# A change to a kernel

A Trainium2 kernel in raw Bass. Each change is traced through the code before it is run; then its result is given, and at the end why.

## The inputs

From the reference program:

~~~python
D_MODEL = 1024
BATCH = 1
SEQ = 512
DEPTH = 2
GRID_W = 64
CTX_LEN = 256
HEAD_DIM = 64
NA_HEADS = 4
NA_WIN_R = 8
NA_WIN_C = 16
ML_HEADS = 4
ML_CONV = 3
ML_CHUNK = 128
MLA_HEADS = 8
MLA_NOPE = 64
MLA_ROPE = 32
MLA_V = 64
Q_LORA = 384
KV_LORA = 256
NA_W = NA_HEADS * HEAD_DIM
ML_W = ML_HEADS * HEAD_DIM
MLA_W = MLA_HEADS * MLA_V
D_MIX = NA_W + ML_W + MLA_W
D_FF = -(-8 * D_MODEL // (3 * 256)) * 256
ROPE_BASE = 10000.0
EPS = 1e-6
Q_BLOCK = 128
NA_SCALE = HEAD_DIM ** -0.5
MLA_SCALE = (MLA_NOPE + MLA_ROPE) ** -0.5
IN_SPLITS = (NA_W, NA_W, NA_W, ML_W, ML_W, ML_W, ML_W, 4 * ML_HEADS, Q_LORA, KV_LORA, MLA_ROPE)
IN_OFFSETS = tuple(sum(IN_SPLITS[:i + 1]) for i in range(len(IN_SPLITS) - 1))
D_IN = sum(IN_SPLITS)
kernel_name = 'hybrid_na_mlstm_mla_dit_block'
_drawn_inputs = setup_inputs
def setup_inputs(seed: int = 0) -> dict:
    key = jax.random.key(seed)
    ks = jax.random.split(key, 24)
    D = D_MODEL
    def nrm(k, shape, s):
        return jax.random.normal(k, shape, jnp.float32) * s
    lin = jnp.linspace(3.0, 6.0, ML_HEADS, dtype=jnp.float32)
    zer = jnp.zeros((ML_HEADS,), jnp.float32)
    gate_base = jnp.concatenate([zer, lin, zer, lin])[None, :]
    return {
        'x': nrm(ks[0], (BATCH, SEQ, D), 1.0),
        'c': nrm(ks[1], (BATCH, D), 1.0),
        'ctx': nrm(ks[2], (BATCH, CTX_LEN, D), 1.0),
        'c_ctx': nrm(ks[3], (D,), 1.0),
        'w_mod': nrm(ks[4], (DEPTH, D, 6 * D), 0.5 * D ** -0.5),
        'b_mod': nrm(ks[5], (DEPTH, 6 * D), 0.02),
        'g_mix': 1.0 + nrm(ks[6], (DEPTH, D), 0.05),
        'g_ffn': 1.0 + nrm(ks[7], (DEPTH, D), 0.05),
        'w_in': nrm(ks[8], (DEPTH, D, D_IN), D ** -0.5),
        'b_gate': gate_base + nrm(ks[9], (DEPTH, 4 * ML_HEADS), 0.1),
        'na_qk_gain': 1.0 + nrm(ks[10], (DEPTH, 2, HEAD_DIM), 0.05),
        'na_rpb': nrm(ks[11], (DEPTH, NA_HEADS, 2 * NA_WIN_R - 1, 2 * NA_WIN_C - 1), 0.2),
        'ml_conv_w': nrm(ks[12], (DEPTH, ML_CONV, 2 * ML_W), ML_CONV ** -0.5),
        'ml_conv_b': nrm(ks[13], (DEPTH, 2 * ML_W), 0.02),
        'ml_head_gain': 1.0 + nrm(ks[14], (DEPTH, ML_HEADS, HEAD_DIM), 0.05),
        'mla_gq': 1.0 + nrm(ks[15], (DEPTH, Q_LORA), 0.05),
        'mla_gkv': 1.0 + nrm(ks[16], (DEPTH, KV_LORA), 0.05),
        'w_uq': nrm(ks[17], (DEPTH, Q_LORA, MLA_HEADS * (MLA_NOPE + MLA_ROPE)), Q_LORA ** -0.5),
        'w_ukv': nrm(ks[18], (DEPTH, KV_LORA, MLA_HEADS * (MLA_NOPE + MLA_V)), KV_LORA ** -0.5),
        'mla_qk_gain': 1.0 + nrm(ks[19], (DEPTH, 2, MLA_NOPE + MLA_ROPE), 0.05),
        'w_out': nrm(ks[20], (DEPTH, D_MIX, D), D_MIX ** -0.5),
        'w_ffn_in': nrm(ks[21], (DEPTH, D, 2 * D_FF), D ** -0.5),
        'w_ffn_out': nrm(ks[22], (DEPTH, D_FF, D), D_FF ** -0.5),
    }
def setup_inputs(seed=0):
    import zlib
    import numpy as np
    out = dict(_drawn_inputs(seed))
    spreads = {}
    factors = {'g_mix': 6.633,
     'na_qk_gain': 8.0,
     'na_rpb': 8.0,
     'ml_conv_b': 36.826,
     'ml_head_gain': 8.0,
     'mla_gq': 8.0,
     'mla_gkv': 8.0,
     'mla_qk_gain': 8.0}
    for name, (base, spread) in spreads.items():
        noise = np.random.default_rng([zlib.crc32(name.encode()), seed]).standard_normal(out[name].shape)
        drawn = base * np.exp(spread * noise) if base else spread * noise
        out[name] = __import__('jax').numpy.asarray(drawn.astype(out[name].dtype))
    for name, factor in factors.items():
        out[name] = (out[name] * factor).astype(out[name].dtype)
    return out
~~~

## The kernel

This version passes the check below. Parts that the changes do not touch are left out, as marked.

~~~python
import concourse.bass as bass
from concourse import mybir
from contextlib import ExitStack
import numpy as np
D_MODEL, SEQ, CTX_LEN, DEPTH = 1024, 512, 256, 2
TOK = CTX_LEN + SEQ
GRID_W, HEAD_DIM = 64, 64
NA_HEADS, NA_WIN_R, NA_WIN_C = 4, 8, 16
ML_HEADS, ML_CHUNK = 4, 128
MLA_HEADS, NOPE, ROPE, V_DIM = 8, 64, 32, 64
QK_DIM = NOPE + ROPE
Q_LORA, KV_LORA = 384, 256
# ... lines 13 to 15 left out
P = 128
KT = D_MODEL // P
TT = TOK // P
CT = CTX_LEN // P
# ... lines 20 to 25 left out
NA_VX = ((2, 3), (6, 7), (7, 8), (4, 5))
NA_TILES = TT + NA_X
NA_VAT = tuple(P * t for t in range(TT)) + tuple(CTX_LEN + 64 + P * t for t in range(NA_X))
# ... lines 29 to 36 stand in the diff
FF_GROUPS = (8, 8, 6)
assert sum(FF_GROUPS) * P == D_FF
FF_IN, FF_OUT = [], []
# ... lines 40 to 49 left out
MOD_GATE = 12
# ... lines 51 to 64 left out
def psum_pair(ps, n):
    return ps[:, 1024 * n + 256:1024 * n + 1024]
def build(nc, x_t, c_t, w_mod, w_stream, cols, rpb, c_f32, c_rope, c_gate, c_dir, out):
# ... lines 68 to 70 left out
    with es:
        def sb(name, shape, dt=fp32, stack=es):
            return stack.enter_context(nc.sbuf_tensor(name, shape, dt))
        def sem(name):
            return es.enter_context(nc.semaphore(name))
# ... lines 76 to 79 left out
        psum = es.enter_context(nc.psum_tensor("psum", [P, 8 * 512], fp32))
        def bank(n):
            return psum[:, 512 * n:512 * n + 512]
# ... lines 83 to 97 left out
        def norm_scope(a):
            d = dict(sq=a("n_sq", [P, 2, TOK]), t=a("n_t", [P, 2, TOK]))
            d["wm0"] = a("wm0", [P, HEAD_SLOTS, KT, 512])
            a("bias_front", [P, 2560])
            d["r"] = a("n_r", [P, TOK])
            return d
        def ring_scope(a):
# ... lines 105 to 112 stand in the diff
            with ExitStack() as s:
                d["vt"] = sb("navt", [P, 2, TOK], fp32, s)
            with ExitStack() as s:
# ... lines 116 to 122 left out
                d["ks"] = sb("naks", [P, 2, TOK], fp32, s)
            d.update(p=a("nap", [P, 3, 512]), rb=a("narpb", [P, 4 * NA_HEADS * NDR]))
            a("na_gap", [P, 368])
# ... lines 126 to 132 stand in the diff
            with ExitStack() as s:
                d["sel2"] = sb("mlsel2", [36, 4 * P], fp32, s)
            d.update(st=a("mlst", [P, 2, TT - 1, 2, 65]), zero=a("mlzero", [P, 65]),
# ... lines 136 to 146 left out
        def ma_scope(a):
            d = dict(cqhi=a("cqhi", [P, 3, TOK], fp32r), cqlo=a("cqlo", [P, 3, TOK], fp32r),
                     ckhi=a("ckhi", [P, 2, TOK], fp32r), cklo=a("cklo", [P, 2, TOK], fp32r),
                     sqk=a("masqk", [P, TOK]), sqq=a("masqq", [P, TOK]), kr=a("krraw", [P, TOK]),
                     qhi=a("maqhi", [P, 2, TOK], fp32r), qlo=a("maqlo", [P, 2, TOK], fp32r),
# ... lines 152 to 159 left out
        RNG, NRM, NA, ML, MA, FF = (scope(f) for f in (ring_scope, norm_scope, na_scope, ml_scope, ma_scope, ff_scope))
# ... lines 161 to 194 left out
        w_used = sem("w_used")
        pe_phase, act_phase, dve_phase = sem("pe_phase"), sem("act_phase"), sem("dve_phase")
        act_chain, dve_chain = sem("act_chain"), sem("dve_chain")
        mod_c, mod_row, mod_tr, mod_add = (sem(x) for x in ("mod_halves", "mod_rows", "mod_turned", "mod_added"))
# ... lines 199 to 209 left out
        sq2, rs2 = sem("head_squares"), sem("head_rsqrt")
        nak_x, nav_x, nav_t, nav_lo = (sem(x) for x in ("na_keys_x", "na_values_out", "na_values_turned", "na_values_lo"))
        bias_ps, bias_ev, o_ps = sem("bias_ps"), sem("bias_ev"), sem("o_ps")
        ml_t, ml_a, ml_d = sem("ml_tensor"), sem("ml_scalar"), sem("ml_vector")
# ... lines 214 to 232 left out
        def u0(l, off):
            return l * UNITS + off
# ... lines 235 to 238 left out
        def ranges(full):
            return [(CTX_LEN, TOK), (0, CTX_LEN)] if full else [(CTX_LEN, TOK)]
# ... lines 241 to 272 left out
        def NAQK(l, pr, part):
            return 3 * (2 * l + pr) + ("q", "kx", "kc").index(part) + 1
        NAK_PARTS = (("kx", slice(CTX_LEN, TOK)), ("kc", slice(0, CTX_LEN)))
        SMALLS = {(k, l): 16 * (2 * l + n) for l in range(DEPTH) for k, n in (("na", 1), ("ml", 2))}
        CHUNKS = (list(range(TT)), list(range(CT))[::-1] + list(range(CT, TT))[::-1])
        def OPS(l, part):
            return 10 * l + (0, 6)[part] + 1
        def counts(names):
# ... lines 281 to 287 stand in the diff
        def ml_each(before, at, behind):
            return before + [x for i in range(MLU) for x in at(i)] + behind
# ... lines 290 to 303 left out
        D_ = counts(lambda full: ml_each(
            ["gates", "cv0", "ck0", "rows", "c", "kw0"],
# ... lines 306 to 450 left out
        def _(pool):
            def lo(u, q, first=False):
                pool.wait_ge(hi_done, u + 1)
                if not first:
                    pool.wait_ge(w_used, u - 1)
# ... lines 456 to 464 left out
        def _(act):
# ... lines 466 to 471 left out
            def hi(u, q, first=False):
                if isinstance(u, int):
                    act.wait_ge(raw_full[q % RAW], 16 * (u // RAW + 1))
                if not first:
                    act.wait_ge(w_used, u - 1)
                A(whi[:, q % 2, :], raw[:, q % RAW, :], ACT.Copy).then_inc(hi_done, 1)
            def his(upto):
                while hi_next[0] < min(upto, DEPTH * UNITS):
                    hi(hi_next[0], hi_next[0], first=hi_next[0] < 2)
                    hi_next[0] += 1
            def barrier(next_unit):
                his(next_unit + 2)
                nph[0] += 1
                act.drain().then_inc(act_phase, 1)
                act.wait_ge(pe_phase, nph[0])
                act.wait_ge(dve_phase, nph[0])
# ... lines 488 to 496 left out
            def mod_row_of(l, n, src):
# ... lines 498 to 501 left out
                A(mrow[:, 256 * (e % 2):256 * (e % 2) + 256], src, ACT.Copy).then_inc(mod_row, 1)
            def square_of(l, which, full, k):
                n0, q0 = 16 * l + 8 * which, 0 if full else CTX_LEN
                if k >= 2:
                    act.wait_ge(sq_used, n0 + k - 1)
                A(norm_bufs(l, which)[0][:, k % 2, q0:], xres[:, k, q0:], ACT.Square).then_inc(sq_done, 1)
            def norm_phase(l, which, full):
                exp_ln_table()
                n0 = 16 * l + 8 * which
                q0 = 0 if full else CTX_LEN
# ... lines 512 to 514 left out
                for k in range(KT if l == 0 or which else 0):
                    if l == 0 and which == 0:
                        act.wait_ge(xin[k], 16)
                    if which:
                        his(u0(l, MA_OUT) + k // 2 + 3)
# ... lines 520 to 522 left out
                rsqrt_of(NRM["r"][:, q0:], psum_pair(psum, 3)[:, q0:], 1.0 / D_MODEL).then_inc(r_done, 1)
# ... lines 524 to 526 left out
                if l == 0 and which == 0:
                    act.wait_ge(dirm_read, 1)
                    head_rows(0, 1)
                    his(1)
                    head_rows(2, 3)
                    his(2)
                for k in range(KT):
# ... lines 534 to 536 left out
                    rr = ranges(full)
                    for r0, r1 in rr:
                        ins = A(hhi[:, k, r0:r1], tb[:, k % 2, r0:r1], ACT.Identity,
# ... lines 540 to 548 stand in the diff
                      bank(f).rearrange("p (r g c) -> p r g c", g=8, c=8), ACT.Copy).then_inc(nav_x, 1)
                for f in range(2):
                    A(NA["vt"][:, f, 0:CTX_LEN], bank(2 + f)[:, 0:CTX_LEN], ACT.Copy).then_inc(nav_x, 1)
# ... lines 552 to 555 left out
                for n in range(5):
                    nt = min(2, NA_TILES - 2 * n)
                    if n == 3:
                        his(u + 2)
                    act.wait_ge(nav_t, 5 * l + n + 1)
                    A(NA["vhi"][:, 2 * n:2 * n + nt, :], turned_values(n)[:, 0:256 * nt].rearrange("p (t n) -> p t n", t=nt),
                      ACT.Copy).then_inc(ev_a, 1)
                his(u + 2)
                if l == 0:
                    for n in range(MOD_HEAD + 1, MOD_GATE - 2):
                        mod_row_of(0, n, gate_bank("chunk"))
                act.wait_ge(w_used, u + 1)
                A(NA["sq"][:, q0:], psum_pair(psum, 2)[:, q0:], ACT.Square).then_inc(sq2, 1)
                if l == 0:
                    mod_row_of(0, MOD_GATE - 2, gate_bank("chunk"))
                his(u + 3)
                act.wait_ge(ev_ps, NAQK(l, 0, "q"))
                rsqrt_of(NA["r"][:, q0:], psum_pair(psum, 0 if l else 1)[:, q0:], 1.0 / HEAD_DIM).then_inc(rs2, 1)
                if l == 0:
                    mod_row_of(0, MOD_GATE - 1, gate_bank("chunk"))
                act.wait_ge(nak_x, 2 * l + 1)
                act.wait_ge(bias_ev, BIAS(l + 1, 0))
                A(NA["ks"][:, 0, CTX_LEN:], psum_pair(psum, 3)[:, CTX_LEN:], ACT.Square).then_inc(sq2, 1)
                act.wait_ge(w_used, u + 2)
                A(NA["ks"][:, 0, 0:CTX_LEN], psum_pair(psum, 3)[:, 0:CTX_LEN], ACT.Square).then_inc(sq2, 1)
                for part, cs in NAK_PARTS:
                    act.wait_ge(ev_ps, NAQK(l, 0, part))
# ... lines 583 to 589 stand in the diff
                act.wait_ge(nak_x, 2 * l + pr + 1)
                A(NA["ks"][:, 0, CTX_LEN:], psum_pair(psum, 3)[:, CTX_LEN:], ACT.Square).then_inc(sq2, 1)
                act.wait_ge(ev_ps, NAQK(l, pr, "q"))
                rsqrt_of(NA["r"][:, q0:], psum_pair(psum, 0)[:, q0:], 1.0 / HEAD_DIM).then_inc(rs2, 1)
                act.wait_ge(w_used, u + 2)
                A(NA["ks"][:, 0, 0:CTX_LEN], psum_pair(psum, 3)[:, 0:CTX_LEN], ACT.Square).then_inc(sq2, 1)
                for part, cs in NAK_PARTS:
# ... lines 597 to 602 stand in the diff
                    nk = 256 if kind == "c" else 512
                    act.wait_ge(s_nmx, s + 1)
                    if s >= 3:
# ... lines 606 to 609 left out
                def scale_of(s, b, kind, t, a):
# ... lines 611 to 613 left out
                    A(p, p, ACT.Copy, scale=stat[:, s % 2, 6:7]).then_inc(s_sc, 1)
                def hi_of(s, b, kind, t, a):
# ... lines 616 to 619 left out
                    A(NA["pthi"][:, b % 2, 0:nk, P * a:P * a + P],
                      bank(3 + s % 2)[:, 0:nk * P].rearrange("p (k q) -> p k q", q=P), ACT.Copy).then_inc(pt_hi, 1)
                for n, st in enumerate(steps):
# ... lines 623 to 627 left out
            def ml_act(l, full):
                rows, tm, e, va, kt = ML["rows"], ML["tm"], ML["e"], ML["va"], ML["kt"]
                q0 = 0 if full else CTX_LEN
                small(ML["mask"][:, :], c_gate)
                his(u0(l, ML_G) + 3)
                act.wait_ge(ml_d, D_(l, "gates"))
# ... lines 634 to 636 left out
                def mod_rows(upto):
                    while l == 0 and nmod[0] < upto:
                        n = nmod[0]
                        mod_row_of(0, n, bank(5)[:, 0:256])
                        nmod[0] += 1
                nmod = [MOD_GATE]
                mod_rows(MOD_GATE + 1)
                his(u0(l, ML_QK) + 3)
                act.wait_ge(ml_d, D_(l, "cv0"))
                A(ML["qk0"][:, 0, :], ML["qk0"][:, 0, :], ACT.Silu).then_inc(ml_a, 1)
                mod_rows(MOD_GATE + 2)
                his(u0(l, ML_QK) + 4)
                act.wait_ge(ml_d, D_(l, "ck0"))
# ... lines 650 to 660 stand in the diff
                    A(va[:, 2 * i:2 * i + 2, :, 0:64],
                      bank((6, 7, 4)[i]).rearrange("p (t h d) -> p t h d", t=2, h=4), ACT.Copy).then_inc(ml_a, 1)
                def keys_of(pr, name, banks):
                    act.wait_ge(ml_t, T_(l, name))
                    A(kt[:, 0:4, P * pr:P * pr + P], banks[0].rearrange("p (t n) -> p t n", t=4), ACT.Copy, scale=HEAD_DIM ** -0.5)
# ... lines 666 to 674 stand in the diff
                act.wait_ge(ml_t, T_(l, "tm"))
                for g in range(2):
                    v = bank(g)[:, 0:432].rearrange("p (c q r) -> p c q r", c=3, q=4)
# ... lines 678 to 684 stand in the diff
                A(ML["dec"][:, :, :], bank(0)[:, 0:24].rearrange("p (x c) -> p x c", x=4), ACT.Copy).then_inc(ml_a, 1)
                def weights(i):
                    h, cs = ml_unit(l, i)
                    for d in range(2):
# ... lines 689 to 691 left out
                        for n, c in enumerate(cs):
# ... lines 693 to 695 left out
                def square(h):
                    act.wait_ge(ml_d, D_(l, f"hs{h}"))
                    if h:
                        act.wait_ge(ml_d, D_(l, f"ss{h - 1}"))
                    c0 = 0 if full else CT
                    A(ML["sq"][:, c0:, :], ML["hsum"][:, h % 2, c0:, :], ACT.Square).then_inc(ml_a, 1)
                def root(h):
                    act.wait_ge(ml_d, D_(l, f"ss{h}"))
                    c0 = 0 if full else CT
                    rsqrt_of(ML["ssq"][:, c0:], ML["ssq"][:, c0:], 1.0 / HEAD_DIM).then_inc(ml_a, 1)
                def keep(j):
                    u = u0(l, MA_CKV) + j
                    act.wait_ge(w_used, u + 1)
                    src, _, _, p0 = latent_input(j, full)
# ... lines 710 to 720 stand in the diff
                        his(u0(l, ML_QK1) + 4)
                        act.wait_ge(ml_d, D_(l, "cq1"))
                        A(ML["qk1"][:, 0, :], ML["qk1"][:, 0, :], ACT.Silu).then_inc(ml_a, 1)
                        act.wait_ge(ml_d, D_(l, "ck1"))
                        A(ML["qk1"][:, 1, :], ML["qk1"][:, 1, :], ACT.Silu).then_inc(ml_a, 1)
# ... lines 726 to 734 left out
                    if i == 7:
                        act.wait_ge(ml_a, A_(l, "raw_q0"))
                        A(MA["kr"][:, q0:], ML["raw"][:, 2, q0:], ACT.Square).then_inc(ml_a, 1)
# ... lines 738 to 744 left out
                A(MA["sqk"][:, q0:], ML["raw"][:, 3, q0:], ACT.Square).then_inc(ml_a, 1)
                A(MA["sqq"][:, q0:], ML["raw2"][:, 0, q0:], ACT.Square).then_inc(ml_a, 1)
                rsqrt_of(MA["r"][:, 1, :], psum_pair(psum, 3), 1.0 / KV_LORA).then_inc(ml_a, 1)
                act.wait_ge(ml_t, T_(l, "nq2"))
                rsqrt_of(MA["r"][:, 0, q0:], psum_pair(psum, 1)[:, q0:], 1.0 / Q_LORA).then_inc(ml_a, 1)
                for j, name in enumerate(MAJ):
                    act.wait_ge(ml_d, D_(l, f"t_{name}"))
                    src, hi_, _, p0 = latent_input(j, full)
                    A(hi_[:, p0:], src[:, p0:], ACT.Copy).then_inc(ml_a, 1)
                u = u0(l, MA_KR)
                act.wait_ge(w_used, u + 1)
                A(ML["raw2"][64:128, 1, :], psum_pair(psum, 3)[64:128, :], ACT.Copy).then_inc(ml_a, 1)
# ... lines 757 to 759 left out
            def latent_act(l, full):
# ... lines 761 to 779 left out
                def v_hi(t):
# ... lines 781 to 783 left out
                    A(v_heads(hhi, t, 1), v[:, :, 1, :], ACT.Copy).then_inc(ma_v, 1)
# ... lines 785 to 807 left out
                def k_round(h):
                    act.wait_ge(k_t, G(h) + 1)
                    A(MA["khi"][0:96, h % 2, :], rk[0:96, :], ACT.Copy).then_inc(k_hi, 1)
                def q_round(h):
                    act.wait_ge(q_t, G(h) + 1)
                    A(MA["qhi"][0:96, h % 2, 0:qw], rq[0:96, 0:qw], ACT.Copy).then_inc(q_hi, 1)
                def row(h, x):
                    src, b = filled("row", h, x)
                    cs = (XQ, CQ)[x]
                    A(MA["qhi"][96:97, h % 2, cs], src[96:97, 0:cs.stop - cs.start], ACT.Copy, scale=-1.0).then_inc(bank_free[b], 1)
# ... lines 818 to 829 left out
                def o_round(h, x):
                    cs, ts = (XQ, CQ)[x], (slice(CTX_LEN, TOK), slice(0, CTX_LEN))[x]
                    act.wait_ge(o_mul, o_count(l, h, x) + 1)
                    A(hhi[:, h // 2, ts], MA["of"][:, cs], ACT.Copy).then_inc(o_hi, 1)
                def lead_in():
# ... lines 835 to 838 left out
                    act.wait_ge(ml_d, D_(l, "latents"))
# ... lines 840 to 898 left out
            def ff_act(l, full):
                q0 = 0 if full else CTX_LEN
                j0 = 0
                for g, n in enumerate(FF_GROUPS):
                    b = u0(l, FF_IN[g])
                    his(b + 4)
                    for j in range(j0, j0 + n):
                        par, u = j % 2, b + 2 * (j - j0)
                        act.wait_ge(w_used, u + 2)
# ... lines 908 to 911 left out
                        else:
                            A(FF["sa"][:, par, q0:], ff_psum(par, 0, full), ACT.Silu).then_inc(ff_sa, 1)
                        his(min(u + 6, b + 2 * n + 2))
                    his(u0(l, FF_OUT[g]) + 4)
                    if full and g == len(FF_GROUPS) - 1:
                        for k in range(KT):
                            his(u0(l, FF_OUT[g]) + k + 3)
                            act.wait_ge(x_free, 2 + l * XPL + (2 + g) * KT + k + 1)
                            square_of(l + 1, 0, True, k)
                    else:
                        his(u0(l, FF_OUT[g]) + KT + (2 if g < len(FF_GROUPS) - 1 else 0))
# ... lines 923 to 927 left out
            for l in range(DEPTH):
                full = l < DEPTH - 1
                norm_phase(l, 0, True)
                na_inputs(l, full)
# ... lines 932 to 940 stand in the diff
                latent_act(l, full)
                barrier(u0(l, MA_OUT))
                norm_phase(l, 1, full)
                his(u0(l, FF0) + 2)
                ff_act(l, full)
                barrier(u0(l + 1, 0))
        @block.tensor
        def _(pe):
            mm = nc.tensor.matmul
            nph, nfill = [0], [0]
            def barrier():
                nph[0] += 1
                pe.drain().then_inc(pe_phase, 1)
                pe.wait_ge(act_phase, nph[0])
                pe.wait_ge(dve_phase, nph[0])
# ... lines 956 to 959 left out
            def unit(u):
                pe.wait_ge(lo_done, 4 * (u + 1))
                return whi[:, u % 2, :], wlo[:, u % 2, :]
            def tiles_of(x):
                return lambda k: x[:, k, :]
            def feature_unit(u, pair, rr, srch=None, srcl=None, m=P, nk=KT, at=0, done=True, tiles=None, last=None):
                srch, srcl = (tiles_of(hhi), tiles_of(hlo)) if srch is None else (srch, srcl)
                wh, wl = whi[:, u % 2, :], wlo[:, u % 2, :]
                for r0, r1 in rr:
                    dst = psum_pair(psum, pair)[0:m, r0:r1]
                    for k in range(nk):
                        c = at + k * m
                        if tiles is not None and r0 == rr[0][0]:
                            pe.wait_ge(h_lo, tiles + k + 1)
                        if last is not None and r0 == rr[0][0] and k == nk - 1:
                            pe.wait_ge(ff_free, last)
                        ins = mm3(dst, wh[:, c:c + m], wl[:, c:c + m], srch(k)[:, r0:r1], srcl(k)[:, r0:r1],
                                  k == 0, k == nk - 1)
                if done:
                    ins.then_inc(w_used, 1)
                return ins
            def out_units(l, part, ubase, nk, oh, ol, rr, ready=None):
                per = UW // (nk * P)
                for m in range(KT):
# ... lines 984 to 992 left out
                    ins.then_inc(w_used if m % per == per - 1 else o_ps, 1)
# ... lines 994 to 1060 left out
            def keep_warm(n, warm_bank=bank(0)[:, 0:256]):
                for _ in range(n):
                    mm(warm_bank, identb[:, :], identb[:, :].unsqueeze(1).broadcast_to([P, 2, P]), start=True, stop=True)
            def norm_phase(l, which, full):
                if l == 0 and which == 0:
                    pe.wait_ge(const_in, 16)
                    pe.wait_ge(small_in, SMALLS["na", 0])
# ... lines 1068 to 1080 left out
            def na_sums(l, pr, part, pair, src, rr):
                pe.wait_ge(sq2, NAQK(l, pr, part))
# ... lines 1083 to 1085 left out
            def na_inputs(l, full):
                ua, ub = u0(l, NA_V), u0(l, NA_V) + 1
                for k in range(KT):
# ... lines 1089 to 1093 left out
                    if k % 4 == 0:
                        wh, wl = unit((ua, ub)[k // 4])
# ... lines 1096 to 1102 left out
                    if k % 4 == 3:
                        ins.then_inc(w_used, 1)
                def turn_values(n):
# ... lines 1106 to 1108 left out
                    for t in range(2 * n, min(2 * n + 2, NA_TILES)):
                        for f in range(2):
                            at = 256 * (t % 2) + P * f
# ... lines 1112 to 1118 stand in the diff
                        pe.wait_ge(bias_ev, BIAS(l, 2 * BIAS_QUADS))
                    if l and g in (0, 2, 5):
                        na_bias(l, (0, 2, 5).index(g))
# ... lines 1122 to 1132 left out
                    if k == 0:
                        wh, wl = unit(u + j)
                    for r0, r1 in ranges(full or j):
                        ins = mm3(psum_pair(psum, 2 + j)[:, r0:r1], wh[:, P * k:P * k + P], wl[:, P * k:P * k + P],
# ... lines 1137 to 1139 left out
                    if k == KT - 1:
                        ins.then_inc(w_used, 1)
                    if g == (12 if l else 9):
                        na_sums(l, 0, "q", 0 if l else 1, NA["sq"], ranges(full))
                na_sums(l, 0, "kx", 1, NA["ks"][:, 0, :], [(CTX_LEN, TOK)])
# ... lines 1145 to 1153 stand in the diff
                feature_unit(u + 1, 3, [(CTX_LEN, TOK)], done=False).then_inc(nak_x, 1)
                na_sums(l, pr, "q", 0, NA["sq"], ranges(full))
# ... lines 1156 to 1162 stand in the diff
                    if s >= 4:
                        pe.wait_ge(s_nmx, s - 2)
# ... lines 1165 to 1167 left out
                    for r0, r1, at in rr:
                        for n, (q, k) in enumerate((("qhi", "khi"), ("qhi", "klo"), ("qlo", "khi"))):
# ... lines 1170 to 1204 left out
            def ml_pe(l, full):
                rows, e, va, selr, qk = ML["rows"], ML["e"], ML["va"], ML["selr"], (ML["qk0"], ML["qk1"])
                nmod = [MOD_GATE]
                def mods_one():
                    if l == 0:
                        n = nmod[0]
                        if n > MOD_GATE:
                            mod_turn(0, n - 1, bank(5)[:, 256:512])
# ... lines 1213 to 1224 stand in the diff
                    for t in (2 * b, 2 * b + 1):
                        dst = bank((6, 7, 4)[b])[:, 256 * (t % 2):256 * (t % 2) + 256]
# ... lines 1227 to 1238 left out
                def turn_out(pr, part, dst):
                    for n, c in enumerate(range(CT, TT) if part == "x" else range(CT)):
# ... lines 1241 to 1254 left out
                def products(i):
                    h, cs = ml_unit(l, i)
                    lo, x = 64 * (h % 2), qk[h // 2]
                    if i:
                        pe.wait_ge(ml_d, D_(l, f"m{i - 1}"))
# ... lines 1260 to 1263 left out
                def intra(i):
                    h, cs = ml_unit(l, i)
                    pe.wait_ge(ml_d, D_(l, f"m{i}"))
                    pe.wait_ge(ml_d, D_(l, f"ad{i - 1}" if i else "s0"))
# ... lines 1268 to 1272 left out
                def inter(i):
                    h, cs = ml_unit(l, i)
                    lo, pr = 64 * (h % 2), h // 2
                    pe.wait_ge(ml_d, D_(l, f"s{pr}"))
                    if i:
                        pe.wait_ge(ml_d, D_(l, f"xw{i - 1}"))
# ... lines 1279 to 1284 left out
                def updates(pr, banks):
                    pe.wait_ge(ml_d, D_(l, f"kw{pr}"))
# ... lines 1287 to 1293 left out
                def latent_piece(j, r):
                    u = u0(l, MA_CKV) + j
                    whole = full or j < 2
                    if r[0]:
                        unit(u)
                        pe.wait_ge(ml_a, A_(l, ("raw_k0", "raw_k1", "raw_q0")[j - 1])) if j else pe.wait_ge(ml_d, D_(l, "s1"))
# ... lines 1300 to 1302 left out
                pe.wait_ge(ml_d, D_(l, "ck0"))
                v_tiles(0)
                mods_one()
                v_tiles(1)
                mods_one()
# ... lines 1308 to 1310 left out
                pe.wait_ge(ml_d, D_(l, "rows"))
                for c in range(TT):
                    for q, row in enumerate((0, 5, 4, 1)):
# ... lines 1314 to 1316 left out
                mods_one()
                v_tiles(2)
                pe.drain().then_inc(w_used, 2)
# ... lines 1320 to 1323 left out
                pe.wait_ge(ml_d, D_(l, "c"))
                exponents(0)
# ... lines 1326 to 1332 stand in the diff
                    if i == 0:
                        unit(u)
                        feature_unit(u, 3, [(CTX_LEN, TOK)], done=False)
                    if i == 2:
                        feature_unit(u + 1, 3, [(0, CTX_LEN)])
# ... lines 1338 to 1346 left out
                    if i == 0:
                        feature_unit(u, 3, [(0, CTX_LEN)])
                    if i == 1:
                        unit(u + 1)
                        pe.wait_ge(ml_d, D_(l, "cq1"))
                        feature_unit(u + 1, 3, [(CTX_LEN, TOK)], done=False)
# ... lines 1353 to 1362 stand in the diff
                    if i == 6:
                        pe.wait_ge(ml_d, D_(l, "hn1"))
# ... lines 1365 to 1367 left out
                    if i == 7 and full:
                        pe.wait_ge(ml_d, D_(l, "o0x"))
                        turn_out(0, "c", bank(5))
                def sums(src, pair, rr, first, last):
                    for r0, r1 in rr:
                        ins = mm(psum_pair(psum, pair)[:, r0:r1], ones, MA[src][:, r0:r1], start=first, stop=last)
                    return ins
                unit(u0(l, MA_CQ) + 2)
                feature_unit(u0(l, MA_CQ) + 2, 1, ranges(full))
# ... lines 1377 to 1379 left out
                pe.wait_ge(ml_d, D_(l, "hn3"))
                pe.wait_ge(ml_d, D_(l, "o0c" if full else "o0x"))
# ... lines 1382 to 1391 left out
            def latent_pe(l, full):
# ... lines 1393 to 1406 left out
                def out_tile(m):
                    u = u0(l, ML_OUT[m // 4])
                    wh, wl = unit(u)
                    if m == 0:
                        pe.wait_ge(ml_d, D_(l, "o1c" if full else "o1x"))
# ... lines 1412 to 1418 left out
                    if m % 4 == 3:
                        pe.drain().then_inc(w_used, 1)
# ... lines 1421 to 1464 left out
                def k_project(h):
                    wh, wl = unit(u0(l, MA_HEAD[h // 2]))
                    if h == 0:
                        pe.wait_ge(ml_d, D_(l, "latents"))
# ... lines 1469 to 1478 left out
                def q_project(h):
# ... lines 1480 to 1491 left out
                    if h % 2:
                        pe.drain().then_inc(w_used, 1)
# ... lines 1494 to 1525 left out
                def lead_in():
# ... lines 1527 to 1547 left out
                    pe.drain().then_inc(w_used, 1)
# ... lines 1549 to 1591 left out
            def ff_in_unit(u, par, ab, full, quarters=False):
# ... lines 1593 to 1598 left out
                q0 = rr[0][0]
# ... lines 1600 to 1606 left out
                ins.then_inc(w_used, 1)
            def ff_first(l, full):
# ... lines 1609 to 1615 left out
                for k in range(KT):
                    pe.wait_ge(h_lo, 16 * l + KT + k + 1)
                    for ab, r0, r1, dst in parts:
                        (wh, wl), c = w[ab], P * k
                        ins = mm3(dst, wh[:, c:c + P], wl[:, c:c + P], hhi[:, k, r0:r1], hlo[:, k, r0:r1], k == 0, k == KT - 1)
                        if k == KT - 1 and (r0 or not full) and (ab == 1 or r1 == TOK):
                            ins.then_inc(w_used, 1)
# ... lines 1623 to 1651 left out
            for l in range(DEPTH):
# ... lines 1653 to 1655 left out
                for pr in range(2):
                    if pr:
                        na_pair(l, pr, full)
                    barrier()
                    att_pe(l, pr)
                    keep_warm(13)
                    barrier()
                out_units(l, 0, NA_OUT, 2, tiles_of(NA["ohi"]), tiles_of(NA["olo"]), ranges(full))
                barrier()
                ml_pe(l, full)
                latent_pe(l, full)
                barrier()
# ... lines 1668 to 1670 left out
                barrier()
        @block.vector
        def _(dve):
# ... lines 1674 to 1679 left out
            def barrier():
                nph[0] += 1
                dve.drain().then_inc(dve_phase, 1)
                dve.wait_ge(pe_phase, nph[0])
                dve.wait_ge(act_phase, nph[0])
# ... lines 1685 to 1714 left out
            def add_square(l, which, full, k):
                n0, q0 = 16 * l + 8 * which, 0 if full else CTX_LEN
# ... lines 1717 to 1719 left out
                if k:
                    dve.wait_ge(sq_used, n0 + k)
                    V.tensor_tensor(acc, acc, sq[:, k % 2, q0:], ALU.add).then_inc(sq_used, 1)
                else:
                    V.tensor_copy(acc, sq[:, 0, q0:]).then_inc(sq_used, 1)
# ... lines 1725 to 1763 left out
            def out_tile(l, part, ubase, nk, full, m):
                per = UW // (nk * P)
                if m % per == per - 1:
                    dve.wait_ge(w_used, u0(l, ubase) + m // per + 1)
# ... lines 1768 to 1779 left out
            def na_query(l, full):
                q0, t = 0 if full else CTX_LEN, NA["t"]
# ... lines 1782 to 1792 left out
            def na_key(l, pr):
                for part, cs in NAK_PARTS:
                    dve.wait_ge(rs2, NAQK(l, pr, part))
# ... lines 1796 to 1821 left out
            def na_inputs(l, full):
# ... lines 1823 to 1830 left out
                dve.wait_ge(rs2, NAQK(l, 0, "q"))
# ... lines 1832 to 1835 left out
            def na_pair(l, pr, full):
                dve.wait_ge(rs2, NAQK(l, pr, "q"))
# ... lines 1838 to 1886 left out
            def ml_dve(l, full):
                rows, tm, e, va, qk, hin = ML["rows"], ML["tm"], ML["e"], ML["va"], (ML["qk0"], ML["qk1"]), ML["hin"]
                small, st, kt, den = ML["small"], ML["st"], ML["kt"], ML["den"]
                c0, q0 = (0, 0) if full else (CT, CTX_LEN)
# ... lines 1891 to 1900 left out
                dve.wait_ge(small_in, SMALLS["ml", l])
                dve.wait_ge(w_used, u0(l, ML_G) + 1)
# ... lines 1903 to 1906 left out
                def conv(pr, a, u, pair):
                    dve.wait_ge(w_used, u + 1)
# ... lines 1909 to 1979 left out
                def join(i):
# ... lines 1981 to 1988 left out
                    dve.wait_ge(ml_d, D_(l, f"xw{i}"))
                    V.tensor_tensor(hin[:, h % 2, :, k0:k0 + n, :], bank(4)[:, 0:130 * n].rearrange("p (d c n) -> p d c n", d=2, c=n),
                                    hs, ALU.add).then_inc(ml_d, 1)
                def normalize(h):
                    dve.wait_ge(ml_d, D_(l, f"ad{2 * h + 1}"))
# ... lines 1994 to 2002 left out
                def squares(h):
                    dve.wait_ge(ml_a, A_(l, f"sq{h}"))
                    if h:
                        dve.wait_ge(ml_d, D_(l, f"hn{h - 1}"))
# ... lines 2007 to 2110 left out
                    V.tensor_tensor(MA["qlo"][0:96, h % 2, 0:qw], rq[0:96, 0:qw], MA["qhi"][0:96, h % 2, 0:qw],
                                    ALU.subtract).then_inc(q_lo, 1)
# ... lines 2113 to 2240 left out
            def ff_dve(l, full):
                q0 = 0 if full else CTX_LEN
                j0 = 0
                for g, n in enumerate(FF_GROUPS):
                    b, bo = u0(l, FF_IN[g]), u0(l, FF_OUT[g])
                    gj, gx = l * HG + j0, l * XPL + (2 + g) * KT
                    for j in range(j0, j0 + n):
                        uf, hi_, lo_ = FF["uf"][:, j % 2, q0:], FF["uhi"][:, j - j0, q0:], FF["ulo"][:, j - j0, q0:]
                        dve.wait_ge(ff_sa, l * HG + j + 1)
                        V.tensor_tensor(uf, FF["sa"][:, j % 2, q0:], ff_psum(j % 2, 1, full), ALU.mult).then_inc(ff_uf, 1)
# ... lines 2251 to 2258 left out
                    for m in range(KT):
                        dve.wait_ge(w_used, bo + m + 1)
# ... lines 2261 to 2287 left out
            for l in range(DEPTH):
# ... lines 2289 to 2294 left out
                for pr in range(2):
                    if pr:
                        na_pair(l, pr, full)
                    barrier()
                    att_dve(l, pr)
                    barrier()
                out_add(l, 0, NA_OUT, 2, full)
                barrier()
                ml_dve(l, full)
                latent_dve(l, full)
                barrier()
# ... lines 2306 to 2309 left out
                barrier()
def weight_units(w_in, w_uq, w_ukv, w_out, w_ffn_in, w_ffn_out):
    na, ml = NA_HEADS * HEAD_DIM, ML_HEADS * HEAD_DIM
    o_v, o_ml = 2 * na, 3 * na
    o_g = o_ml + 4 * ml
# ... lines 2315 to 2319 left out
    for l in range(DEPTH):
        def put(u, *parts):
            flat = np.concatenate([x.reshape(P, -1) for x in parts], axis=1)
            s[l, u, :, :flat.shape[1]] = flat
        wi = rows(w_in[l])
        tile = lambda c: wi[:, :, c:c + P]
        for half in range(2):
# ... lines 2327 to 2337 stand in the diff
        put(ML_G, g)
        for i in range(3):
            put(MA_CQ + i, tile(o_cq + P * i))
        for i in range(2):
            put(MA_CKV + i, tile(o_ckv + P * i))
# ... lines 2343 to 2347 left out
        put(MA_KR, r)
# ... lines 2349 to 2351 left out
        put(MA_V, ukv[..., NOPE:])
        for j in range(MLA_HEADS // 2):
            put(MA_HEAD[j], uq[:, :, 2 * j], ukv[:, :, 2 * j, :NOPE], uq[:, :, 2 * j + 1], ukv[:, :, 2 * j + 1, :NOPE])
        wo = rows(w_out[l]).reshape(P, KT, KT, P)
        for j in range(2):
            put(NA_OUT + j, wo[:, 0:2, 4 * j:4 * j + 4].transpose(0, 2, 1, 3))
            put(ML_OUT[j], wo[:, 2:4, 4 * j:4 * j + 4].transpose(0, 2, 1, 3))
        for j in range(4):
            put(MA_OUT + j, wo[:, 4:8, 2 * j:2 * j + 2].transpose(0, 2, 1, 3))
# ... lines 2361 to 2461 left out
~~~

## The check

Each version is built for the chip and then run in the instruction-level simulator with its race detector on. The run must end, and the outputs must be finite and agree with the reference within bounds. A version can fail by a data race, a semaphore race, a deadlock, NaN or inf, wrong values, a read of memory that it has not written, or a refusal by the build. The simulator fills memory that was never written with NaN and refuses most reads of bytes that still belong to an earlier tile. The race detector takes semaphore waits and drains, with what follows from them, as order. Queue order serves between TensorE's matmuls and transposes, except in the row-tile case below; on another engine it does not order a compute instruction's write after an earlier compute instruction's read, whatever the distance. It also counts as data races, when nothing orders them, two engines on one PSUM bank and 32-partition quadrant, reads included; two matmuls from different row tiles of one tiling mode into one bank and quadrant; and two Pool instructions in which different Q7 cores both read or both write the same 16 partitions, the cores being counted from each operand's start partition. A wait on an engine's compute instruction covers its earlier compute instructions. Most reads of SBUF or PSUM bytes last written under another tensor's name are refused, padding included.

## Change 1, to the kernel above

~~~diff
--- before.py
+++ after.py
@@ -29,8 +29,8 @@
 BIAS_QUADS = 3
 MASKS_AT = 3 * P + 122 + 2
 UW = 1024
-NA_V, NA_QK, NA_OUT = 0, 2, 6
-ML_G, ML_QK, ML_O, ML_V, ML_QK1 = 8, 9, 11, 13, 15
+NA_V, NA_QK, NA_OUT = 0, (2, 5), 8
+ML_G, ML_QK, ML_O, ML_V, ML_QK1 = 10, 11, (4, 7), 13, 15
 MA_CKV, MA_CQ, MA_KR, MA_V, MA_OUT = 17, 19, 22, 25, 30
 ML_OUT, MA_HEAD = (23, 26), (24, 27, 28, 29)
 FF0 = 34
@@ -105,8 +105,7 @@
             a("below_ring", [P, RING_AT])
             return dict(wm=a("wm", [P, RING, 4, 256]), row=a("modrow", [P, 512]))
         def na_scope(a):
-            a("na_spare", [P, 2, TOK])
-            d = dict(qhi=a("naqhi", [P, TOK], fp32r), qlo=a("naqlo", [P, TOK], fp32r),
+            d = dict(oraw=a("na_osig", [P, 2, TOK]), qhi=a("naqhi", [P, TOK], fp32r), qlo=a("naqlo", [P, TOK], fp32r),
                      khi=a("nakhi", [P, TOK], fp32r), klo=a("naklo", [P, TOK], fp32r),
                      vhi=a("navhi", [P, NA_TILES, 256], fp32r), vlo=a("navlo", [P, NA_TILES, 256], fp32r),
                      ohi=a("naohi", [P, 2, TOK], fp32r), olo=a("naolo", [P, 2, TOK], fp32r))
@@ -126,7 +125,7 @@
             d["ptlo"] = a("naptlo", [P, 2, 4, 256], fp32r)
             return d
         def ml_scope(a):
-            d = dict(qk1=a("mlqk1", [P, 2, TOK]), osig=a("mlosig", [P, 2, TOK]),
+            d = dict(osig=a("mlosig", [P, 2, TOK]), qk1=a("mlqk1", [P, 2, TOK]),
                      va=a("mlva", [P, TT, ML_HEADS, 65]), kt=a("mlkt", [P, TT, 256]),
                      tm=a("mltm", [P, TT, 4, 36]), chi=a("mlchi", [36, TOK], fp32r), clo=a("mlclo", [36, TOK], fp32r),
                      selr=a("mlselr", [36, 8 * P], fp32r))
@@ -281,7 +280,7 @@
             per = [names(l < DEPTH - 1) for l in range(DEPTH)]
             return lambda l, n: sum(len(x) for x in per[:l]) + per[l].index(n) + 1
         MLU = 2 * ML_HEADS
-        MOD_ML = MOD_GATE + 8
+        MOD_ML = MOD_GATE + 6
         def ml_unit(l, i):
             g, full = i % 2, l < DEPTH - 1
             return i // 2, (list(range(3 * g, 3 * g + 3)) if full else [2 + 2 * g, 3 + 2 * g])
@@ -540,9 +539,9 @@
                                 bias=mods[:, l, 24 * which + k, cls(r0):cls(r0) + 1])
                     ins.then_inc(h_hi, 1)
                     if which == 0 and k == 6:
-                        his(u0(l, NA_QK) + 1)
+                        his(u0(l, NA_QK[0]) + 1)
             def na_inputs(l, full):
-                u, q0 = u0(l, NA_QK), 0 if full else CTX_LEN
+                u, q0 = u0(l, NA_QK[0]), 0 if full else CTX_LEN
                 act.wait_ge(w_used, u0(l, NA_V) + 2)
                 for f in range(2):
                     A(NA["vt"][:, f, CTX_LEN:].rearrange("p (g r c) -> p r g c", r=8, c=8),
@@ -583,7 +582,7 @@
                     rsqrt_of(NA["ks"][:, 1, cs], psum_pair(psum, 1)[:, cs], 1.0 / HEAD_DIM).then_inc(rs2, 1)
                 his(u + 4)
             def na_pair(l, pr, full):
-                u, q0 = u0(l, NA_QK) + 2 * pr, 0 if full else CTX_LEN
+                u, q0 = u0(l, NA_QK[pr]), 0 if full else CTX_LEN
                 act.wait_ge(w_used, u + 1)
                 his(u + 3)
                 A(NA["sq"][:, q0:], psum_pair(psum, 2)[:, q0:], ACT.Square).then_inc(sq2, 1)
@@ -597,6 +596,10 @@
                     act.wait_ge(ev_ps, NAQK(l, pr, part))
                     rsqrt_of(NA["ks"][:, 1, cs], psum_pair(psum, 1)[:, cs], 1.0 / HEAD_DIM).then_inc(rs2, 1)
                 his(u + 4)
+            def gate_out(l, pr, full):
+                q0 = 0 if full else CTX_LEN
+                act.wait_ge(w_used, u0(l, ML_O[pr]) + 1)
+                A(NA["oraw"][:, pr, q0:], psum_pair(psum, 0)[:, q0:], ACT.Copy)
             def att_act(l, pr):
                 steps = PLAN[l, pr]
                 def exp_of(s, b, kind, t, a):
@@ -650,11 +653,7 @@
                 A(ML["qk0"][:, 1, :], ML["qk0"][:, 1, :], ACT.Silu).then_inc(ml_a, 1)
                 mod_rows(MOD_GATE + 3)
                 for i in range(2):
-                    u = u0(l, ML_O) + i
-                    act.wait_ge(w_used, u + 1)
-                    A(ML["osig"][:, i, q0:], psum_pair(psum, i)[:, q0:], ACT.Sigmoid).then_inc(ml_a, 1)
-                    his(u + 3)
-                    mod_rows(MOD_GATE + 4 + i)
+                    A(ML["osig"][:, i, q0:], NA["oraw"][:, i, q0:], ACT.Sigmoid).then_inc(ml_a, 1)
                 exp_ln_table()
                 def v_of(i):
                     act.wait_ge(ml_t, T_(l, f"v{i}"))
@@ -666,9 +665,9 @@
                     A(kt[:, 4:6, P * pr:P * pr + P], banks[1][:, 0:256].rearrange("p (t n) -> p t n", t=2), ACT.Copy,
                       scale=HEAD_DIM ** -0.5).then_inc(ml_a, 1)
                 v_of(0)
-                mod_rows(MOD_GATE + 6)
+                mod_rows(MOD_GATE + 4)
                 v_of(1)
-                mod_rows(MOD_GATE + 7)
+                mod_rows(MOD_GATE + 5)
                 act.wait_ge(ml_d, D_(l, "rows"))
                 A(ML["small"][:, 3, :], ML["small"][:, 2, :], ACT.Exp).then_inc(ml_a, 1)
                 keys_of(0, "kt0", (bank(2), bank(3)))
@@ -678,7 +677,7 @@
                     A(tm[:, 3 * g:3 * g + 3, 0, :], v[:, :, 0, :], ACT.Copy)
                     ins = A(tm[:, 3 * g:3 * g + 3, 1:4, :], v[:, :, 1:4, :], ACT.Exp)
                 ins.then_inc(ml_a, 1)
-                mod_rows(MOD_GATE + 8)
+                mod_rows(MOD_GATE + 6)
                 v_of(2)
                 his(u0(l, ML_V) + 4)
                 act.wait_ge(ml_t, T_(l, "dec"))
@@ -710,11 +709,16 @@
                     A(src[:, p0:], psum_pair(psum, 3 if j < 4 else 1)[:, p0:], ACT.Copy).then_inc(ml_a, 1)
                     his(u + 3)
                 weights(0)
+                mod_rows(MOD_GATE + 7)
                 for i in range(MLU):
+                    if i == 3:
+                        mod_rows(MOD_GATE + 10)
                     if i < MLU - 1:
                         weights(i + 1)
-                    if 1 <= i <= 4:
-                        mod_rows(MOD_ML + i)
+                    if 1 <= i <= 2:
+                        mod_rows(MOD_GATE + 7 + i)
+                    if 3 <= i <= 4:
+                        mod_rows(MOD_GATE + 8 + i)
                     if i in (2, 4, 6):
                         square(i // 2 - 1)
                     if i == 2:
@@ -932,9 +936,10 @@
                 for pr in range(2):
                     if pr:
                         na_pair(l, pr, full)
-                    barrier(u0(l, NA_QK) + 2 * pr + 2)
+                    gate_out(l, pr, full)
+                    barrier(u0(l, ML_O[pr]) + 1)
                     att_act(l, pr)
-                    barrier(u0(l, NA_QK) + 2 * pr + 2)
+                    barrier(u0(l, ML_O[pr]) + 1)
                 his(u0(l, ML_G))
                 barrier(u0(l, ML_G))
                 ml_act(l, full)
@@ -1112,7 +1117,7 @@
                             ins = nc.tensor.transpose(turned_values(n)[:, at:at + P], NA["vt"][:, f, NA_VAT[t]:NA_VAT[t] + P], ident)
                     ins.then_inc(nav_t, 1)
                 pe.wait_ge(small_in, SMALLS["na", l])
-                u = u0(l, NA_QK)
+                u = u0(l, NA_QK[0])
                 for g in range(16):
                     if g == 8:
                         pe.wait_ge(nav_lo, 5 * l + 5)
@@ -1145,9 +1150,14 @@
                 na_sums(l, 0, "kc", 1, NA["ks"][:, 0, :], [(0, CTX_LEN)])
                 if l == 0:
                     pe.wait_ge(mod_add, 3)
-                keep_warm(40)
+                gate_out(l, 0, full)
+            def gate_out(l, pr, full):
+                u = u0(l, ML_O[pr])
+                unit(u)
+                pe.wait_ge(rs2, NAQK(l, pr, "q"))
+                feature_unit(u, 0, ranges(full))
             def na_pair(l, pr, full):
-                u = u0(l, NA_QK) + 2 * pr
+                u = u0(l, NA_QK[pr])
                 unit(u)
                 feature_unit(u, 2, ranges(full))
                 unit(u + 1)
@@ -1156,7 +1166,7 @@
                 feature_unit(u + 1, 3, [(0, CTX_LEN)])
                 na_sums(l, pr, "kx", 1, NA["ks"][:, 0, :], [(CTX_LEN, TOK)])
                 na_sums(l, pr, "kc", 1, NA["ks"][:, 0, :], [(0, CTX_LEN)])
-                keep_warm(40)
+                gate_out(l, pr, full)
             def att_pe(l, pr):
                 steps = PLAN[l, pr]
                 def scores(s, b, kind, t, a):
@@ -1213,12 +1223,10 @@
                         if n < MODC:
                             ring_chunk(0, n, bank(5))
                         nmod[0] += 1
-                for i, pair in enumerate((0, 1, 3, 0, 1)):
+                for i, pair in enumerate((0, 1, 3)):
                     u = u0(l, ML_G) + i
                     unit(u)
-                    if i >= 3:
-                        pe.wait_ge(ml_d, D_(l, ("gates", "cv0")[i - 3]))
-                    feature_unit(u, pair, ranges(full or i < 3))
+                    feature_unit(u, pair, ranges(True))
                     mods_one()
                 (ah, al), (bh, bl) = unit(u0(l, ML_V)), unit(u0(l, ML_V) + 1)
                 def v_tiles(b):
@@ -1326,7 +1334,10 @@
                 pe.wait_ge(ml_a, A_(l, "dec"))
                 products(0)
                 updates(0, (bank(1), bank(4)))
+                mods_one()
                 for i in range(MLU):
+                    if i == 3:
+                        mods_one()
                     if i < MLU - 1:
                         exponents(i + 1)
                     u = u0(l, ML_QK1)
@@ -1353,10 +1364,9 @@
                     if i == 3:
                         pe.wait_ge(ml_a, A_(l, "kt1"))
                         updates(1, (bank(6), bank(7)))
-                    if i < 4:
+                    if i < 5:
                         mods_one()
                     if i == 4:
-                        mods_one()
                         latent_piece(0, (CTX_LEN, TOK))
                     if i >= 4:
                         latent_piece(i - 4, (0, CTX_LEN))
@@ -2327,11 +2337,11 @@
             put(NA_V + half, wi[:, 4 * half:4 * half + 4, o_v:o_v + na])
             put(ML_V + half, wi[:, 4 * half:4 * half + 4, o_ml + 2 * ml:o_ml + 3 * ml])
         for pr in range(2):
-            put(NA_QK + 2 * pr, tile(P * pr))
-            put(NA_QK + 2 * pr + 1, tile(na + P * pr))
+            put(NA_QK[pr], tile(P * pr))
+            put(NA_QK[pr] + 1, tile(na + P * pr))
             put((ML_QK, ML_QK1)[pr], tile(o_ml + P * pr))
             put((ML_QK, ML_QK1)[pr] + 1, tile(o_ml + ml + P * pr))
-            put(ML_O + pr, tile(o_ml + 3 * ml + P * pr))
+            put(ML_O[pr], tile(o_ml + 3 * ml + P * pr))
         g = np.zeros((P, KT, P), np.float32)
         for at, n in ((0, 0), (64, 1), (32, 2), (96, 3)):
             g[:, :, at:at + ML_HEADS] = wi[:, :, o_g + ML_HEADS * n:o_g + ML_HEADS * (n + 1)]
~~~

### Trace

1. The diff in order.
 - Unit numbers: `NA_QK = (2, 5)`, `ML_O = (4, 7)`, `NA_OUT = 8`, `ML_G = 10`, `ML_QK = 11`; 13 and up are unchanged.
 - `na_spare` becomes `oraw` ("na_osig"), with the same [P, 2, TOK].
 - In `ml_scope`, `osig` and `qk1` swap places.
 - `MOD_ML` drops from +8 to +6.
 - `NA_QK[0]` and `NA_QK[pr]` replace the scalar in ACT.
 - ACT gains `gate_out`, copying pair 0 to `oraw`. The sigmoids read `oraw` instead of PSUM.
 - `mod_rows` calls are renumbered, and the barrier arguments change.
 - PE gains `gate_out` in place of `keep_warm(40)`. The ML unit loop shrinks from five to three, and `mods_one` calls move.
 - The host packing follows the new numbers.

2. Units. In use order: V 0-1, QK 2-3, O 4, QK 5-6, O 7, OUT 8-9, G 10, QK 11-12, V 13-14, QK1 15-16. Each number occurs once, and the host puts use the same names. PE order is V, pair 0, gate, `na_pair`, gate, `out_units`, then ML. `w_used` therefore still rises in unit order, and `w_used >= u + 1` still means unit u is done.

3. Can `his` starve or deadlock the NA phase?
 - For l=0, u=2. `his(u + 3)` issues hi(4), which waits for w_used 3, meaning the q unit is done. The later `his(u + 4)` issues hi(5), which waits for 4, meaning unit 3 is done; ACT has already waited for `u + 2` = 4.
 - PE `gate_out` needs `unit(4)`, which is already issued. ACT then waits for w_used 5, and `barrier(5)` runs his(7): hi(6) waits for 5, which is met.
 - For pair 1, u=5. `his(8)` has hi(7) waiting for 6, and `his(9)` has hi(8) waiting for 7, both already waited. The gate brings 8, and `barrier(8)` runs his(10) with hi(9) waiting for 8.
 - `barrier(u0(l, ML_G))` runs his(12). hi(11) waits for 10, which PE's out units supply before PE's barrier.

   No cycle appears here.

4. ML staging after the two O units leave. `his(ML_G + 3)` covers unit 12 (w_used 11), `his(ML_QK + 3)` covers 13 (12) and `his(ML_QK + 4)` covers 14 (13). PE's `unit(u0(l, ML_V) + 1)` needs 14, so the removed `his(u + 3)` calls are not missed. `his(ML_V + 4)` takes 15 and 16 as before.

5. PSUM of the new gate product. Pair 0 is columns 256-1023, that is bank 0's upper half and bank 1. The range (256, 768) lands on columns 512-1023, all of bank 1; (0, 256) lands in bank 0. Neither crosses a bank.

   Are earlier readers finished? At l=1 the q sums lie in pair 0. `pe.wait_ge(rs2, NAQK(l, pr, "q"))` follows ACT's read of them, and the same holds for both pr=1 calls. At l=0 the q sums lie in pair 1. The mod work there is behind `mod_add >= 3`, which stands directly before `gate_out`; the mapping of `gate_bank` is left out. Turned values were released by `nav_lo >= 5*l + 5` at g=8. Bias is covered too: ACT waits for `bias_ev` before the kx square, and PE's kx sums wait for that square.

   ACT reads only after `w_used >= u + 1`. The pages make that increment an engine-attached completion, and the feature unit attaches it to its last matmul. The next PE writes lie beyond a drain barrier. No bank conflict is found.

6. `oraw` bytes. `n_sq` seems to share the start, if scopes share a base; `scope` is left out. ACT's copy waits for w_used 5, which follows PE's h_lo-driven V and QK units, which follow the normalization that consumes DVE's sums. That closes the write after the read.

   The copy has no increment of its own, yet `act.drain()` in the following barrier covers it before the sigmoid reads. NA tensors keep their places through attention and the out phase, so the read is under the name "na_osig". At l=1 both copy and sigmoid use `q0:`.

   The sigmoid writes the same bytes under "mlosig", one element in place each; i=0 and i=1 are disjoint. Would another ML tensor write over `oraw[1]` first? `qk1` now starts at 2*TOK, beyond `oraw`'s end. Had `osig` stayed second, a write of `qk1` would have been the concern; the swap removes it.

7. Does the swap expose `osig` to MA writes inside `ml_act`? `cqhi` is MA's first 3*TOK. It covered `qk1` and `osig[0]`; it now covers all of `osig` plus `qk1[0]`. ACT writes it after `act.wait_ge(ml_d, D_(l, f"t_{name}"))`. DVE's `o1x` and `o1c` read `osig[1]`. If those come before the cq `t_` entries in `D_`, the wait covers them. That part of `D_` is left out, so this is not proved. `osig[1]` formerly lay under `cqlo[0]`, which also required an early last read, though not quite as early.

8. Removed PE waits "gates" and "cv0" protected pairs 0 and 1 from the O products. Those products are gone. The next printed wait is `ck0`, later in the DVE list than both, and V tiles use banks 6, 7 and 4. Nothing reuses pairs 0 or 1 before it in printed lines.

9. Mod chunks. PE calls: 3 + 2 + 1 + 1 before the loop = 7, then one at i=3's head and five for i<5, 13 in all, as before (5+2+1+4+1). Call k turns row 11+k, so it needs `mod_rows(+k)`, and `mod_rows(+k)` needs call k-1.
 - First trips: ACT +1, +2 and +3 come around gates, cv0 and ck0. PE call 3 follows v_tiles(0), after ck0 and +3. +4 follows v0, call 4 follows v1, call 5 follows tm, and +6 follows tm.
 - Call 6 needs +6, which is done. +7 stands after weights(0), whose exponents(0) PE has already issued.
 - Middle: i=0 call 7 needs +7. i=1 is +8 and call 8, i=2 is +9 and call 9. At the i=3 head ACT does +10 after call 9, and PE call 10 waits for it. weights(4) follows exponents(4), then come +11 and call 11.
 - Last: i=4 is +12, then call 12.

   The chain alternates without a cycle in printed lines.

10. Is something between ACT's i=2 body and its i=3 head waiting for PE's i=3? Among the printed waits are cq1 and ck1; PE supplies the keys by `feature_unit(u + 1, 3, [(0, CTX_LEN)])` at i=2, ahead of the new call. The kt1 turn and copy lie in left-out lines, so their side of the boundary is not visible. DVE's additions of turned columns are also unseen; calls 2 to 8 come later than before, which a strictly placed DVE wait could turn into a stall.

11. `ml_a` order is unchanged: two Silu, then two Sigmoid increments. The sigmoids drop their w_used waits along with the PSUM reads that needed them. The operands are legal for ScalarE: SBUF to SBUF, and fp32 PSUM to SBUF.

12. No fault follows from the printed lines. The riskiest new access is the in-place sigmoid on bytes copied two phases earlier, closed by the drain in `barrier(u0(l, ML_O[pr]) + 1)`. Remaining doubt lies in the `cqhi` overlay of `osig` and in the i=3 handshake, both decided by left-out lines. The forecast is that the version passes.

Verdict before the run: it passes the check (chance of passing: 70 in 100).

### Result

The version passed the check. It also gave the right result on a Trainium2 chip.

## Why change 1 passed

A near version read memory that it had not written, or went out of bounds:

~~~text
RuntimeError: Attempt to read data for sbuf tensor mlosig (id: 41) accessed memory that's potentially conflicting with
  - na_osig (line 73, 
~~~

From that version to this one:

~~~diff
--- before.py
+++ after.py
@@ -654,5 +654,5 @@
                 mod_rows(MOD_GATE + 3)
                 for i in range(2):
-                    A(ML["osig"][:, i, q0:], ML["osig"][:, i, q0:], ACT.Sigmoid).then_inc(ml_a, 1)
+                    A(ML["osig"][:, i, q0:], NA["oraw"][:, i, q0:], ACT.Sigmoid).then_inc(ml_a, 1)
                 exp_ln_table()
                 def v_of(i):
~~~

The weakest place is the handover from the NA scope to the ML scope. `gate_out` writes the raw gate values as `NA["oraw"]`, the tensor "na_osig"; the sigmoid later writes `ML["osig"]`, the tensor "mlosig". The rule comes from the stated check: most reads of bytes last written under another tensor's name are refused. The line that keeps it right is `A(ML["osig"][:, i, q0:], NA["oraw"][:, i, q0:], ACT.Sigmoid)`: its source carries the name of the tensor that the copy wrote.

The near version differs only in that source, `ML["osig"]`. Its message says that reading "mlosig" conflicts with "na_osig", so the message itself names the pair and shows that the two overlap. The cause is therefore the source's name.

The near run tests neither of two further lines. Exchanging the order in `ml_scope` puts `qk1` at 2*TOK, past the two TOK rows of `oraw`; in the old order `qk1` came first, though in the printed lines PE takes unit `ML_QK1` only after its wait for "dec", which ACT signals after the sigmoids. And the copy has no increment of its own, but `act.drain()` in the following barrier orders it before the sigmoid.

No chip run of the near version is shown; the message concerns ownership of bytes and does not show that the chip would compute anything wrong.

The trace in hindsight. The forecast was right. Step 6 decided it: the read is "under the name "na_osig"". Its concern about `qk1` in the old order is not borne out by the printed lines: the products for `qk1` come behind PE's wait for "dec", and so behind the sigmoids, in either order. Step 12 credits the barrier's drain, which supplies order; the name that the near run tests is in step 6.

Step 10 is false in "calls 2 to 8 come later than before". In step 9's numbering, from 0, call 2 still follows the third ML unit. The calls that move later are 3 to 9; call 10 goes only from the end of i=2 to the head of i=3.

Steps 5, 6, 7 and 10 leaned on left-out lines: `gate_bank`, `scope`, part of `D_`, and the kt1 and DVE lines. The pass reports no fault from the `cqhi` overlay or the i=3 handshake in the simulator; the chip run gave the right result.

To carry over. When data stays in place while its bytes pass from one scope's tensor to another's, check that the first read still uses the name of the tensor that wrote them, and that no other tensor of the new scope is written over them before that read.
